# A change to a kernel

A Trainium2 kernel in Tile. Each change is traced through the code before it is run; then its result is given, and at the end why.

## The inputs

From the reference program:

~~~python
D_MODEL = 2048
BATCH = 1
SEQ = 256
DEPTH = 1
GRID_W = 64
CTX_LEN = 256
NORM_EPS = 1e-6
RW_HEADS = 16
RW_HEAD_DIM = 64
RW_WIDTH = RW_HEADS * RW_HEAD_DIM
RW_DECAY_RANK = 96
RW_ICLR_RANK = 96
RW_GATE_RANK = 64
RW_GN_EPS = 64e-5
RW_COLS = 3 * RW_WIDTH + 2 * RW_DECAY_RANK + 2 * RW_ICLR_RANK + RW_GATE_RANK
RW_SPLITS = (RW_WIDTH, 2 * RW_WIDTH, 3 * RW_WIDTH, 3 * RW_WIDTH + 2 * RW_DECAY_RANK,
             3 * RW_WIDTH + 2 * RW_DECAY_RANK + 2 * RW_ICLR_RANK)
GDN_HEADS = 8
GDN_HEAD_DIM = 128
GDN_WIDTH = GDN_HEADS * GDN_HEAD_DIM
GDN_CONV = 5
GDN_CHUNK = 64
GDN_CONV_COLS = 3 * GDN_WIDTH
GDN_AB_COLS = 4 * GDN_HEADS
GATE_COLS = 2 * D_MODEL
IN_SPLITS = (RW_COLS, RW_COLS + GDN_CONV_COLS, RW_COLS + GDN_CONV_COLS + GDN_WIDTH,
             RW_COLS + GDN_CONV_COLS + GDN_WIDTH + GDN_AB_COLS)
N_IN = IN_SPLITS[-1] + GATE_COLS
FFN_HIDDEN = -(-8 * D_MODEL // (3 * 256)) * 256
kernel_name = 'hybrid_rwkv7_gdn_dit_block'
~~~

The reference program's inputs, by name, type and shape:

~~~text
x: float32 [1, 256, 2048]
c: float32 [1, 2048]
ctx: float32 [1, 256, 2048]
c_ctx: float32 [2048]
w_ada: float32 [1, 2048, 12288]
b_ada: float32 [1, 12288]
norm1_w: float32 [1, 2048]
w_in: float32 [1, 2048, 11744]
rw_mu: float32 [1, 3520]
rw_w0: float32 [1, 2, 1024]
rw_w2: float32 [1, 2, 96, 1024]
rw_a0: float32 [1, 2, 1024]
rw_a2: float32 [1, 2, 96, 1024]
rw_g2: float32 [1, 64, 1024]
rw_k_k: float32 [1, 1024]
rw_k_a: float32 [1, 1024]
rw_r_k: float32 [1, 16, 64]
rw_ln_w: float32 [1, 1024]
rw_ln_b: float32 [1, 1024]
gdn_conv_w: float32 [1, 5, 3072]
gdn_a_log: float32 [1, 2, 8]
gdn_dt_bias: float32 [1, 2, 8]
gdn_norm_w: float32 [1, 128]
merge_p_a: float32 [1, 1024, 2048]
merge_p_b: float32 [1, 1024, 2048]
w_out: float32 [1, 2048, 2048]
norm2_w: float32 [1, 2048]
ffn_w_gate_up: float32 [1, 2048, 11264]
ffn_w_down: float32 [1, 5632, 2048]
final_norm_w: float32 [2048]
~~~

## The kernel

This version passes the check below. Parts that the changes do not touch are left out, as marked.

~~~python
import itertools
from contextlib import ExitStack
import numpy as np
import concourse.bacc as bacc
import concourse.bass as bass
import concourse.tile as tile
from concourse import mybir
from concourse.bass_utils import run_bass_kernel_spmd
F32 = mybir.dt.float32
F32R = mybir.dt.float32r
AF = mybir.ActivationFunctionType
ALU = mybir.AluOpType
PSUM = bass.MemoryType.PSUM
DRAM = bass.MemoryType.DRAM
P = 128
D = 2048
KT = D // P
T = 256
HID = 5632
NH = HID // P
NPAIR = 8
NGH = 8
DECAY = 0.6065306597126334
GATES_A, GATES_B = ((6, 3, 0, 2, 3, 3, 1, 3), (3, 0, 0, 0, 0, 2, 6, 8))
LAT = dict(dma=2.4, hop=0.3, own=0.1, grp=32, crank=-1, cg=4, turn=0.13)
LNEXP = "natural_log_exp_and_others"
SIGM = "sigmoid_and_others"
UNIT = 64 * 64 + 64
_C = {}
# ... lines 30 to 35 left out
NC_COLS = _n
_P = {}
# ... lines 38 to 43 left out
NP_COLS = _n
def const_array():
    c = np.zeros((P, NC_COLS), np.float32)
    def put(name, a):
        lo, hi = _C[name]
        c[:, lo:hi] = np.asarray(a, np.float32).reshape(P, hi - lo)
# ... lines 50 to 57 left out
    same = (i % 16)[:, None] == np.arange(16)[None]
# ... lines 59 to 68 left out
class Places:
    def __init__(self, pool, arena, *tags):
        self.pool, self.slots, at = pool, {}, 0
        for tag, n, bufs in tags:
            self.slots[tag] = itertools.cycle([arena[:, at + n * i:at + n * i + n] for i in range(bufs)])
            at += n * bufs
    def tile(self, shape, dtype, tag=None, name=None, bufs=1):
        tag = tag or name
        if tag not in self.slots:
            return self.pool.tile(shape, dtype, tag=tag, name=name, bufs=bufs)
        t = next(self.slots[tag])[:, :int(np.prod(shape[1:]))]
        ax = "abcd"[:len(shape) - 1]
        return t.rearrange(f"p ({' '.join(ax)}) -> p {' '.join(ax)}", **dict(zip(ax, shape[1:])))
HOP = LAT['hop']
class Op:
    def __init__(self, lane, cost, call, kind=None):
        self.lane, self.cost, self.call, self.kind = lane, cost, call, kind
class Lane:
    def __init__(self, engine, fixed, each, own, psum=0.0):
        self.engine, self.fixed, self.each, self.own, self.psum = engine, fixed, each, own, psum
    def __getattr__(self, name):
        def op(out, *a, **k):
            if name == "preload_act_table_set":
                return Op(self, 1.3, lambda: self.engine.preload_act_table_set(out))
            if name == "dma_start":
                return Op(self, 0.6 if self.each > 0.002 else 0.33, lambda: self.engine.dma_start(out, *a))
            n = int(np.prod(out.shape[1:]))
            kind = "full"
            if name == "transpose" and len(a) == 2:
                cost = 0.109
            elif name == "matmul":
                rows, m = a[0].shape[0], out.shape[0]
                if a[0].dtype == F32R:
                    cost, kind = 0.0035 + 0.000448 * n, "split"
                elif rows <= 64 and m <= 64:
                    cost, kind = 0.026 if rows < 64 else max(0.06, 0.05 + 0.00015 * n), (rows, m)
                elif m <= 64:
                    cost, kind = 0.085 if m == 64 else 0.12, (rows, m)
                else:
                    cost = (0.0054 + 0.00167 * n) * (1.22 if rows == 96 else 1)
            else:
                psum = a and getattr(a[0], "tensor", None) is not None and "PSum" in type(a[0].tensor).__name__
                cost = (self.psum if psum else self.fixed) + self.each * n
                if name == "tensor_tensor_scan":
                    cost *= 1.9
                elif name == "scalar_tensor_tensor" and not psum:
                    cost *= 1.2
            return Op(self, cost, lambda: getattr(self.engine, name)(out, *a, **k), kind)
        return op
class Loads:
    def __init__(self, queue):
        self.queue, self.free = queue, 0.0
    def __call__(self, out, src, slow=1.0):
        self.queue.dma_start(out, src)
        cost = int(np.prod(out.shape)) * 4 / 360e3 * slow
        self.free = max(self.free, weave.now) + cost
        return self.free + LAT["dma"] - weave.now
class Issued(Loads):
    def __call__(self, out, src, slow=1.0):
        yield self.queue.dma_start(out, src)
        cost = int(np.prod(out.shape)) * 4 / 360e3 * slow
        self.free = max(self.free, weave.now) + cost
        return self.free + LAT["dma"] - weave.now
class Banks:
    def __init__(self, pool, tag, n):
        self.pool, self.tag, self.free = pool, tag, [0.0] * n
    def tile(self):
        return self.pool.tile([P, 512], F32, tag=self.tag, name=self.tag)
class Weave:
    def __init__(self):
        self.work, self.free, self.done, self.now, self.kind = [], {}, {}, 0.0, "split"
    def add(self, rank, gen, at=None):
        now = self.now
        w = [rank, gen, None, now if at is None else at, None, None]
        self.work.append(w)
        self.step(w, None)
        self.now = now
# ... lines 146 to 160 left out
    def there(self, w):
        x = w[5]
        if isinstance(x, tuple) and isinstance(x[0], Banks):
            return len(x[0].free) >= len(x)
        return bool(x.free) if isinstance(x, Banks) else x in self.done
    def take(self, w):
        x = w[5]
        w[5] = None
        if isinstance(x, tuple) and isinstance(x[0], Banks):
            w[3] = max([w[3]] + [b.free.pop(0) for b in x])
            return [b.tile() for b in x]
        if isinstance(x, Banks):
            w[3] = max(w[3], x.free.pop(0))
            return x.tile()
        w[3] = max(w[3], self.done[x] + HOP)
    def ready(self, *name):
        self.done[name] = self.now
    def release(self, banks):
        banks.free.append(self.now)
# ... lines 180 to 220 left out
def emit(ctx: ExitStack, tc, A, out, dbg=None):
    nc = tc.nc
    V, S, G, Q = nc.vector, nc.scalar, nc.gpsimd, nc.sync
    E = nc.tensor
    global weave
    weave = Weave()
    dq = Loads(Q)
    e, v, s = Lane(E, 0.0, 0.0, 0.0), Lane(V, 0.07, 0.00104, LAT["own"], 0.13), Lane(S, 0.09, 0.00086, LAT["own"], 0.165)
    g = Lane(G, 0.06, 0.0024, LAT["own"])
    aq = Issued(s)
    ent = ctx.enter_context
    cst = ent(tc.tile_pool(name="cst", bufs=1))
    wp = ent(tc.tile_pool(name="wp", bufs=2))
    pmm = ent(tc.tile_pool(name="pmm", bufs=3, space=PSUM))
    pa = ent(tc.tile_pool(name="pa", bufs=2, space=PSUM))
    pi = ent(tc.tile_pool(name="pi", bufs=1, space=PSUM))
    psq = ent(tc.tile_pool(name="psq", bufs=2, space=PSUM))
    dpool = ent(tc.tile_pool(name="dpool", bufs=1, space=DRAM))
    C = cst.tile([P, NC_COLS], F32, name="C")
    Q.dma_start(C, A["consts"])
    PR = cst.tile([P, NP_COLS], F32, name="PR")
    Q.dma_start(PR, A["prm"])
    def c_(name):
        return C[:, _C[name][0]:_C[name][1]]
    def p_(name, i=None, rows=P):
        lo, hi = _P[name]
        if i is None:
            return PR[:rows, lo:hi]
        return PR[:rows, lo + i:lo + i + 1]
# ... lines 250 to 256 left out
    mmb, pab, pib, psb = Banks(pmm, "mm", 3), Banks(pa, "pa", 2), Banks(pi, "pi", 1), Banks(psq, "s", 2)
    def pst(pool, tag, shape=None):
        return pool.tile([P, 512], F32, tag=tag, name=tag)
    mod = cst.tile([P, 96], F32, name="mod")
    NMU = 29
    om = cst.tile([P, NMU], F32, name="om")
    mq = cst.tile([P, NMU, 4], F32, name="mq")
    mc = cst.tile([P, NMU, 2], F32, name="mc")
# ... lines 265 to 270 left out
    omka = cst.tile([P, 8], F32, name="omka")
    V.tensor_scalar(omka, p_("ka"), -1.0, 1.0, ALU.mult, ALU.add)
    scanm = cst.tile([P, 512], mybir.dt.bfloat16, name="scanm")
    V.memset(scanm, 1.0)
    zero = cst.tile([P, 130], F32, name="zero")
# ... lines 276 to 279 left out
    def load_w(src, M, nk, kchunk=8, ks=0, into=None):
# ... lines 281 to 283 left out
        for k0, k1 in zip([ks] + ends, ends):
            n = k1 - k0
            if into is None:
                raw = wpool[0].tile([P, 8, P], F32, tag="wraw", name="wraw", bufs=wbufs[0])
                hi = wpool[0].tile([P, 8, P], F32R, tag="whi", name="whi", bufs=wbufs[1])
                lo = wpool[0].tile([P, 8, P], F32R, tag="wlo", name="wlo", bufs=wbufs[2])
            else:
                raw = into[2].tile([P, 8, P], F32, tag="wr", name="wr")
# ... lines 292 to 302 left out
    def gemm(ps, wt, X, n, first=True, last=True):
        Xh, Xl = X
        for i, (k, hi, lo) in enumerate(wt):
            E.matmul(ps, hi, Xh[:, k, :n], start=first and i == 0, stop=False)
            E.matmul(ps, hi, Xl[:, k, :n], start=False, stop=False)
            E.matmul(ps, lo, Xh[:, k, :n], start=False, stop=last and i == len(wt) - 1)
    def split(hi, lo, src):
        S.copy(hi, src)
        V.tensor_sub(lo, src, hi.bitcast(F32))
    hx_ctx = ExitStack()
    hx = hx_ctx.enter_context(tc.tile_pool(name="hx", bufs=1, side="right"))
    H2 = (hx.tile([P, KT, 2, T], F32R, name="hxh"), hx.tile([P, KT, 2, T], F32R, name="hxl"))
    HX = tuple(t.rearrange("p k a t -> p k (a t)") for t in H2)
    def rms_scale(pool, parts, n, name):
        ps = pst(pa, "pa")
        for i, sq in enumerate(parts):
            E.matmul(ps[:, :n], ones, sq, start=i == 0, stop=i == len(parts) - 1)
        r = pool.tile([P, n], F32, tag=name, name=name)
        S.activation(r, ps[:, :n], AF.Ln, bias=eps, scale=1.0 / D)
        S.activation(r, r, AF.Exp, scale=-0.5)
        return r
    def square_sum(pool, src, acc, first):
        sq = pool.tile([P, T], F32, tag="sq", name="sq", bufs=3)
        S.activation(acc if first else sq, src, AF.Square)
        return sq
    ck = cst.tile([P, KT, 2], F32, name="ck")
    Q.dma_start(ck, A["ck"])
    S.activation(ck, ck, AF.Silu)
    scr = [dpool.tile([2 * 8 * 2 * UNIT], F32, name=f"scr{i}") for i in range(2)]
    tscr = [dpool.tile([2 * 8 * 2 * UNIT], F32, name=f"tscr{i}") for i in range(2)]
    NE = 8
    with tc.tile_pool(name="p0", bufs=1) as p0, \
            tc.manual_schedule(engines={mybir.EngineType.PE, mybir.EngineType.DVE, mybir.EngineType.Activation,
                                        mybir.EngineType.SP}):
        modc = p0.tile([P, 32], F32, name="modc")
        xt = p0.tile([P, KT, T], F32, name="xt")
        ct = p0.tile([P, KT, T], F32, name="ct")
        ckr = p0.tile([P, KT, 2, 16], F32, name="ckr")
        low = [pst(pi, "pi"), pst(pmm, "mm"), pst(psq, "s"), pst(psq, "s"), pst(pmm, "mm"), pst(pa, "pa")]
        LOWS = ((0, P, 512), (P, P, 512), (2 * P, P, 512), (3 * P, 96, 512), (480, P, 512), (608, P, T))
        NL = 736
        aws, lws = {}, {}
        def load_ada(e, c):
            w = aws[e, c] = p0.tile([P, 4, 4, P], F32, tag="aw", name="aw", bufs=6)
            Q.dma_start(w, A["ada_first"][e, :, 4 * c:4 * c + 4])
        def load_low(e):
            lws[e] = [wp.tile([P, 8, P], F32, tag="wraw", name="wraw", bufs=3).rearrange("p k m -> p (k m)")[:, :NL]
                      for _ in range(2)]
            for k in range(2):
                Q.dma_start(lws[e][k], A["w_low"][e, :, k])
# ... lines 353 to 359 left out
        ps = pst(pa, "pa")
        for k in range(KT):
            sq = p0.tile([P, 2, T], F32, tag="sq", name="sq", bufs=2)
# ... lines 363 to 365 left out
        rs = p0.tile([P, 2, T], F32, name="rs")
        S.preload_act_table_set(LNEXP)
        S.activation(rs.rearrange("p a t -> p (a t)"), ps, AF.Ln, bias=eps, scale=1.0 / D)
        S.activation(rs, rs, AF.Exp, scale=-0.5)
        s1 = p0.tile([P, 2, 16], F32, name="s1")
        def ada_part(ps, e, c):
            for i in range(4):
                k = 4 * c + i
                for g in range(4):
                    E.matmul(ps[32 * g:32 * g + 32, 0:P], ckr[:, k].rearrange("p a b -> p (a b)"), aws[e, c][:, i, g],
                             start=k == 0, stop=k == KT - 1)
        def rows_of(e, ps, between):
            rows = p0.tile([P, 2, T], F32, tag="sq", name="rows", bufs=2)[:, 0, 0:P]
# ... lines 379 to 396 left out
        def low_split(e):
            res = []
            for k in range(2):
                pool = p0 if e % 2 else wp
                hi, lo = (pool.tile([P, 8, P] if pool is wp else [P, NL], F32R, tag=f"{t}{k}" if pool is p0 else t, name=t,
                                    bufs=1 if pool is p0 else 2) for t in ("whi", "wlo"))
                if pool is wp:
                    hi, lo = (t.rearrange("p k m -> p (k m)")[:, :NL] for t in (hi, lo))
                S.copy(hi, lws[e][k])
                V.tensor_sub(lo, lws[e][k], hi.bitcast(F32))
                res.append((hi, lo))
            return res
        def low_products(e, w):
            for ps, (o, m, n) in zip(low, LOWS):
                for k in range(2):
                    gemm(ps[:m, :n], [(2 * e + k, w[k][0][:, o:o + m], w[k][1][:, o:o + m])], HX, n,
                         e == 0 and k == 0, e == NE - 1 and k == 1)
                yield
        before = None
# ... lines 416 to 435 left out
        for t in tscr:
            Q.dma_start(t.rearrange("(p a n) -> p a n", p=P, a=8), zero.unsqueeze(1).to_broadcast([P, 8, 130]))
    def shift(ps, M, j, dst, ctx_part=True):
        n = 512 if ctx_part else T
        yield s.activation(dst[:M, :n], ps[:M, :n], AF.Identity, scale=om[:M, j:j + 1])
        pg = ps[:M, 0:T].rearrange("p (r w) -> p r w", w=64)
        dg = dst[:M, 0:T].rearrange("p (r w) -> p r w", w=64)
        def add(o, i, sc):
            return v.scalar_tensor_tensor(o, i, sc, o, ALU.mult, ALU.add)
# ... lines 445 to 448 left out
        if ctx_part:
            yield add(dst[:M, T + 1:512], ps[:M, T:511], mc[:M, j, 0:1])
            yield add(dst[:M, T:511], ps[:M, T + 1:512], mc[:M, j, 1:2])
    def blocks(t, n):
        a = t[0:16]
        return bass.AP(a.tensor, a.offset, [[1040, n], [64, 16], [1, 16]])
    def unit_rows(t, h, u0, nu):
        a = t[0:16]
        return bass.AP(a.tensor, a.offset + (2 * u0 + h) * UNIT, [[64, 64], [2 * UNIT, nu], [1, 64]])
    def invert(pool, Lt, parts, nu, which, full, fill):
        h2 = nu // 2
        late = 0.0 if nu == 16 else 1.2
        sl, tl = scr[which], tscr[which]
        T0 = pool.tile([P, nu, 64], F32, tag="iv0", name="T0")
        Tx = pool.tile([P, nu, 64], F32, tag="ivx", name="Tx", bufs=2)
        us = (slice(0, h2), slice(h2, nu))
        flip = T0[:, us[0]]
        for h in range(2):
            r = slice(64 * h, 64 * h + 64)
            for u0, ap in parts(h, 0):
                yield v.transpose(flip[r, u0:u0 + ap.shape[1], :], ap)
            w = yield from aq(unit_rows(sl, h, 0, h2), flip[r], 2)
            for u0, ap in parts(h, 1):
                w = yield from aq(unit_rows(sl, h, h2 + u0, ap.shape[1]), ap, 2)
        yield w + late
        nb = nu * 8
        xt = pool.tile([P, 512], F32, tag="XT", name="XT")
        X, TT = (xt[:, i:i + 256].rearrange("p (a b) -> p a b", a=16) for i in (0, 256))
        w = yield from aq(X[:nb], blocks(sl, nb), 2)
        yield fill.memset(TT, 0.0)
        yield fill.memset(xt[:, 256::17], 1.0)
        yield w + late
        prod = pool.tile([P, 64], F32, tag="prod", name="prod")
        for j in range(15):
            n, m = 15 - j, j + 1
            pr = prod[:nb, :n * m].rearrange("p (i c) -> p i c", c=m)
            yield v.tensor_mul(pr, X[:nb, j + 1:, j:j + 1].to_broadcast([nb, n, m]),
                               TT[:nb, j:j + 1, :m].to_broadcast([nb, n, m]))
            yield v.tensor_add(TT[:nb, j + 1:, :m], TT[:nb, j + 1:, :m], pr)
        yield (yield from aq(blocks(tl, nb), TT[:nb], 2))
        for h in range(2):
            r = slice(64 * h, 64 * h + 64)
            yield from aq(T0[r, us[0]], unit_rows(tl, h, 0, h2), 2)
            w = yield from aq(Tx[r, us[1]], unit_rows(tl, h, h2, h2), 2)
        yield w + late
        yield v.transpose(Tx[:, us[0]], T0[:, us[0]])
        yield v.transpose(T0[:, us[1]], Tx[:, us[1]])
        def N_(h, u):
            return T0[64 * h:64 * h + 64, u, :]
        def Nt_(h, u):
            return Tx[64 * h:64 * h + 64, u, :]
        fours = [(h, u, 32 * b, slice(64 * h + 32 * b, 64 * h + 32 * b + 32)) for u in range(nu) for h in range(2) for b in range(2)]
        Qm = xt[:, :16 * nu].rearrange("p (u c) -> p u c", c=16)
        ps = yield pib
        pv = ps[:, 0:32 * nu].rearrange("p (k u c) -> p k u c", k=2, c=16)
        yield [e.matmul(pv[r, 0, u], Lt(h, u)[b:b + 32, b:b + 32], T0[r, u, b + 16 * (u // h2):b + 16 * (u // h2) + 16],
# ... lines 505 to 514 left out
        quads = []
# ... lines 516 to 521 left out
        def out(t, d, h, ps, low):
            rows = slice(64 * h + 32 * d, 64 * h + 32 * d + 32) if low else slice(64 * h + 32 - 32 * d, 64 * h + 64 - 32 * d)
            cols = slice(32 - 32 * d, 64 - 32 * d) if low else slice(32 * d, 32 * d + 32)
            return (s.copy if h else v.tensor_copy)(t[rows, us[d], cols],
                                                    ps[rows, 0:32 * h2].rearrange("p (i c) -> p i c", c=32))
        ps = yield pib
        yield [e.matmul(ps[dst, 32 * i:32 * i + 32], Lt(h, u)[cs, cd], T0[src, u, cs], start=True, stop=True)
               for i, h, u, src, dst, cs, cd in quads]
        qo = pool.tile([P, h2, 32], F32, tag="ivo", name="qo")
        yield v.tensor_copy(qo, ps[:, 0:32 * h2].rearrange("p (i c) -> p i c", c=32))
        yield [e.matmul(ps[src, 32 * i:32 * i + 32], qo[dst, i, :], Tx[dst, u, cd], start=True, stop=True)
               for i, h, u, src, dst, cs, cd in quads]
        for h in range(2):
            yield [out(Tx, d, h, ps, True) for d in range(2)]
        weave.release(pib)
        if full:
            ps = yield pib
            yield [e.matmul(ps[dst, 32 * i:32 * i + 32], Tx[dst, u, cd], qo[dst, i, :], start=True, stop=True)
                   for i, h, u, src, dst, cs, cd in quads]
            for h in range(2):
                yield [out(T0, d, h, ps, False) for d in range(2)]
            weave.release(pib)
        return N_, Nt_, Tx
    oad = dpool.tile([8, P, T], F32, name="oad")
    abd = dpool.tile([4, 32, P], F32, name="abd")
    gtok = cst.tile([P, 4, 16], F32, name="gtok")
    btok = cst.tile([P, 4, 16], F32, name="btok")
    egc = cst.tile([P, 4, 16], F32, name="egc")
    eta = cst.tile([P, 4, 16], F32, name="eta")
    egl = cst.tile([P, 4, 16], F32, name="egl")
    sgd_ = dpool.tile([8, P, 4, 512], F32, name="sgd_")
    arp = ent(tc.tile_pool(name="arp", bufs=1))
    arena = arp.tile([P, 9544], F32, name="arena")
# ... lines 555 to 558 left out
    rs = rk_ctx.enter_context(tc.tile_pool(name="rs", bufs=1, reuse_waits="tile"))
    def c3(t):
        return t.rearrange("p (c t) -> p c t", t=64)
    rpool = rs
    rs = Places(rs, arena, *rplaces)
    half = (slice(0, 64), slice(64, 128))
    pr = [{} for _ in range(NPAIR)]
    def turn(src, g0, ng, put):
        ps = yield pab
        yield [e.transpose(ps[:, P * g:P * g + P], src[:, P * (g0 + g):P * (g0 + g) + P], ident) for g in range(ng)]
        for j in range(2):
            yield [put(j, i, ps[half[i], 0:P * ng].rearrange("p (g k) -> p g k", k=P)[:, :, 64 * j:64 * j + 64])
                   for i in range(2)]
        weave.release(pab)
# ... lines 573 to 575 left out
    sgd = rs.tile([64, T], F32, tag="sgd", name="sgd")
    def lowrank_out(p, j, ps, so):
        yield s.activation(so, ps, AF.Sigmoid, bias=p_("w0" if j < 2 else "a0", 8 * (j % 2) + p))
        weave.release(psb)
        yield s.dma_start(sgd_[p, :, j], so)
        yield 2.5
        if j == 3:
            weave.ready("lowrank", p)
    def lowrank():
        yield s.preload_act_table_set(SIGM)
        lin = rs.tile([P, 2, 8, 2, 64], F32, tag="KB", name="lin", bufs=2).rearrange("p a b c d -> p (a b c d)")[:96].rearrange("p (j t) -> p j t", j=4)
        raw = rs.tile([P, 4, 64], F32, tag="Y", name="raw").rearrange("p a b -> p (a b)")[:64]
        ab = rs.tile([P, 512], F32, tag="XT", name="ab")[:32]
# ... lines 589 to 598 left out
        out = [rs.tile([P, 8, 2, 64], F32, tag=f"VX{i}", name="lo").rearrange("p a b c -> p (a b c)") for i in range(2)]
        out = [t[:, n:n + 512] for t in out for n in (0, 512)]
        for p in range(NPAIR):
# ... lines 602 to 606 left out
            if p % 2 == 0:
                w = wp.tile([P, 8, P], F32, tag="wraw", name="wraw", bufs=3)
# ... lines 609 to 613 left out
    def prepare(p):
# ... lines 615 to 617 left out
        k = rs.tile([P, 512], F32, tag="k", name="k")
# ... lines 619 to 622 left out
        r = rs.tile([P, T], F32, tag="r", name="r")
# ... lines 624 to 629 left out
        kk = rs.tile([P, 512], F32, tag="kkn", name="kkn")
        yield s.activation(kk, k, AF.Square, scale=p_("kk", p))
        ps = yield pab
        yield e.matmul(ps, bd64, kk, start=True, stop=True)
        inv = rs.tile([P, 512], F32, tag="t1", name="inv")
        yield s.activation(inv, ps, AF.Ln, bias=eps)
        weave.release(pab)
        yield s.activation(inv, inv, AF.Exp, scale=-0.5)
        yield v.scalar_tensor_tensor(kk, k, p_("kk", p), inv, ALU.mult, ALU.mult)
        for d in range(2):
            if p:
                yield "grams", p - 1, d
            sg = rs.tile([P, 512], F32, tag="sg", name="sg")
            dq(sg, sgd_[p, :, d, :])
            ic = rs.tile([P, 512], F32, tag="ic", name="ic", bufs=2)
            yield dq(ic, sgd_[p, :, 2 + d, :])
            cs = sg
            ei = rs.tile([P, 8, 65], F32, tag="ei", name="ei")
# ... lines 648 to 656 left out
            en = rs.tile([P, 512], F32, tag="t1", name="en")
            yield s.activation(en, cs, AF.Exp, scale=DECAY)
            if not d:
# ... lines 660 to 663 left out
                o["et"] = et = rs.tile([P, 16], F32, tag="et", name="et", bufs=3)
                o["LT"] = rs.tile([P, 2, 8, 64], F32, tag="LT", name="LT", bufs=2)
            yield v.tensor_copy(et[:, 8 * d:8 * d + 8].unsqueeze(2), end)
            la = o["la", d] = rs.tile([P, 4, 2, P], F32, tag=f"LAl{d}", name="LAl", bufs=3)
            lc = o["lc", d] = rs.tile([P, 4, 2, 64], F32, tag=f"LAc{d}", name="LAc", bufs=3)
# ... lines 669 to 672 left out
            kd = rs.tile([P, 512], F32, tag=f"kd{d}", name="kd")
            yield v.tensor_scalar(kd, ic, p_("ka", p), omka[:, p:p + 1], ALU.mult, ALU.add)
            yield v.tensor_mul(kd, kd, k)
            if d == 0:
                if p > 2:
                    yield "out", p - 3
                o["kb"] = kb = rs.tile([P, T], F32, tag="bon", name="bon", bufs=3)
# ... lines 680 to 691 left out
    def grams(p, d):
        o = pr[p]
        yield "prepared", p, d
        LT, la, lc, ic, kt = o["LT"], o["la", d], o["lc", d], o["ic", d], o["kt", d]
        def m4(a, b, rows):
            return rmask[rows, d, a:b].unsqueeze(1).to_broadcast([64 if rows != slice(0, P) else P, 4, b - a])
        p1, p2 = yield pab, pab
# ... lines 699 to 707 left out
        p1, p2 = yield pab, pab
        yield [e.matmul(ps[h if src is ic else half[1 - j], P * c:P * c + P], src[h, 64 * c:64 * c + 64], la[h, c, j, :],
                             start=True, stop=True) for c in range(4) for ps, src in ((p1, ic), (p2, kt)) for j, h in enumerate(half)]
        pv = p1.rearrange("p (c t) -> p c t", t=P)
# ... lines 712 to 718 left out
        if d == 0:
            o["Pm"] = rs.tile([P, 2, 4, 64], F32, tag="Pm", name="Pm", bufs=3)
        yield v.tensor_mul(o["Pm"][:, d], pv[:, :, 64:P], m4(64, P, slice(0, P)))
        weave.release(pab)
        if d == 0:
            if p > 1:
                yield "scan", p - 2
            o["KB"] = rs.tile([P, 2, 8, 2, 64], F32, tag="KB", name="KB", bufs=2)
        else:
            yield "grams", p, 0
        KB = o["KB"]
        yield from turn(ic, 0, 4, lambda j, i, w: s.copy(KB[half[j], d, i::2, j, :], w))
        yield from turn(kt, 0, 4, lambda j, i, w: s.copy(KB[half[1 - j], d, i::2, j, :], w))
        weave.ready("grams", p, d)
    def inverse(p):
        o = pr[p]
        for d in range(2):
            yield "LT", p, d
        if p:
            yield "inverse", p - 1
        LT = o["LT"]
        _, o["Tt"], _ = yield from invert(rs, lambda h, u: LT[64 * h:64 * h + 64, u // 8, u % 8, :],
                                          lambda h, d: [(0, LT[64 * h:64 * h + 64, d])], 16, p % 2, False, g)
        weave.ready("inverse", p)
    def values(p):
        o = pr[p]
        yield "vgemm", p
        o["v"] = val = rs.tile([P, 512], F32, tag="v", name="v")
        yield from shift(o["vps"], P, 16 + p, val)
        weave.release(mmb)
        yield "keys", p
        bon = o["kb"]
        ps = yield pab
        yield e.matmul(ps[:, :T], bd64, bon, start=True, stop=True)
        yield v.scalar_tensor_tensor(bon, ps[:, :T], 0.5, val[:, 0:T], ALU.mult, ALU.mult)
        weave.release(pab)
        weave.ready("values", p)
    def scan(p):
# ... lines 757 to 760 left out
        VX = []
        for i, g0 in enumerate((2, 0)):
            vx = rs.tile([P, 8, 2, 64], F32, tag=f"VX{i}", name="VX")
            yield from turn(o["v"], g0, 2, lambda j, i, w: s.copy(
                vx.rearrange("p (d c) s k -> p d c s k", d=2)[half[1 - j], :, i::2, j, :],
                w.unsqueeze(1).to_broadcast([64, 2, 2, 64])))
            VX.append(vx)
        weave.ready("turned", p)
        yield "inverse", p
        for d in range(2):
            yield "grams", p, d
        LAl, LAc, KB, Pm, Tt, et = [o["la", d] for d in range(2)], [o["lc", d] for d in range(2)], o["KB"], o["Pm"], o["Tt"], o["et"]
        Y = rs.tile([P, 4, 64], F32, tag="Y", name="Y")
        for n in range(8):
            m = n % 4
            vx, la = (VX[0], LAc) if n < 4 else (VX[1], LAl)
            cm = (m, 3 - m)
            cs_ = tuple(c + 4 * (n < 4) for c in cm)
            both = slice(m, 8 - m, 7 - 2 * m)
            dh = [(d, j, h) for d in range(2) for j, h in enumerate(half)]
            ps = yield psb
            ops = []
            for d, j, h in dh:
                w = slice(0, P) if n else half[1 - j]
                ops.append(e.matmul(ps[h, 64 * d:64 * d + 64], la[d][w, cm[d], j, 0:64], vx[w, 4 * d + cm[d], j, :],
                                    start=True, stop=True))
            yield ops
            R1 = rs.tile([P, 2, 64], F32, tag="R1", name="R1")
            yield s.copy(R1.rearrange("p d t -> p (d t)"), ps[:, 0:P])
            yield [e.matmul(ps[h, P + 64 * d:P + 64 * d + 64], Tt(j, 8 * d + cs_[d]), R1[h, d, :], start=True, stop=True)
                   for d, j, h in dh]
            acc = yield psb
            ops = []
            if 0 < n < 7:
                for j, h in enumerate(half):
                    ops.append(e.matmul(c3(acc[h, 0:P]), ident[h, h], vx[h, both, j, :], start=True, stop=False))
            if n >= 4:
                for d, j, h in dh:
                    ops.append(e.matmul(acc[h, P + 64 * d:P + 64 * d + 64], vx[:, 4 * d + cm[d], j, :],
                                        la[d][:, cm[d], j, 64:P], start=n == 7 and d == 0, stop=False))
            if ops:
                yield ops
            for j, h in enumerate(half):
                yield s.copy(vx[h, both, j, :], c3(ps[h, P:2 * P]))
            weave.release(psb)
            ops = []
            if n < 7:
                for d, j, h in dh:
                    ops.append(e.matmul(acc[h, 64 * d:64 * d + 64], KB[:, d, cs_[d], j, :], vx[:, 4 * d + cm[d], j, :],
                                        start=n == 0 and d == 0, stop=n < 4 and d == 1))
            if n >= 4:
                for d, j, h in dh:
                    ops.append(e.matmul(acc[h, P + 64 * d:P + 64 * d + 64], vx[h, 4 * d + cm[d], j, :], Pm[h, d, cm[d], :],
                                        start=False, stop=d == 1))
            yield ops
            if n < 7:
# ... lines 817 to 831 left out
        g2 = rs.tile([P, P], F32, tag="gate", name="g2")[:64]
        Q.dma_start(g2, A["g2"][:, P * p:P * p + P])
        ps = yield pab
        yield e.matmul(ps[:, T:], g2, sgd, start=True, stop=True)
        gate = rs.tile([P, T], F32, tag="y3", name="gate")
# ... lines 837 to 839 left out
        y2 = rs.tile([P, T], F32, tag="y2", name="y2")
# ... lines 841 to 844 left out
        yield s.activation(y2, y2, AF.Exp, scale=-0.5)
# ... lines 846 to 853 left out
    gts_ = dpool.tile([40, P, T], F32, name="gts_")
    gate_next = iter(range(40))
    def gate_out(pool, j, ps):
        g = pool.tile([P, T], F32, tag="gt", name="gt")
        yield s.copy(g, ps[:, :T])
        weave.release(mmb)
        Q.dma_start(gts_[j], g)
    def cast(src, i):
        raws = []
        for c in range(2):
            raw = wp.tile([P, 8, P], F32, tag="wraw", name="wraw", bufs=3)
            raws.append((raw, weave.now + dq(raw, src[:, 8 * c:8 * c + 8, :])))
        for c, (raw, at) in enumerate(raws):
# ... lines 867 to 869 left out
            hi, lo = (wp.tile([P, 8, P], F32R, tag=t, name=t) for t in ("whi", "wlo"))
# ... lines 871 to 891 left out
        def choose():
            for i, (what, p, need) in enumerate(todo):
                if need is None or weave.done.get(need, 1e9) <= weave.now:
                    return todo.pop(i)[:2]
        def source(what, p):
            return A["w128"][48 + p if what == "g" else 3 * p + "kvr".index(what) if what in "kvr" else 24 + 3 * p + "KVQ".index(what)]
# ... lines 898 to 937 left out
    class Shared:
        def __init__(self):
            self.arena = Places(None, arena, *gplaces)
        def tile(self, shape, dtype, tag=None, name=None, bufs=1):
            tag = tag or name
            if tag not in shared:
                return self.arena.tile(shape, dtype, tag=tag, name=name)
            own, n, bufs = shared[tag]
            t = rpool.tile(first[own], F32, tag=own, name=name, bufs=bufs)
            if len(first[own]) > 2:
                ax = "abcd"[:len(first[own]) - 1]
                t = t.rearrange(f"p {' '.join(ax)} -> p ({' '.join(ax)})")
            ax = "abcd"[:len(shape) - 1]
            t = t[:, :int(np.prod(shape[1:]))]
            return t.rearrange(f"p ({' '.join(ax)}) -> p {' '.join(ax)}", **dict(zip(ax, shape[1:])))
    gs = Shared()
    hd = [{} for _ in range(NGH)]
    nbtok = cst.tile([P, 4, 16], F32, name="nbtok")
    al = cst.tile([P, 1], F32, name="al")
    ob = gs.tile([P, 8, T], F32, name="ob")
    gorder = ([2, 3, 0, 1], [3, 2, 1, 0])
    TF = []
    def begin():
# ... lines 961 to 963 left out
        l2s = gs.tile([P, 512], F32, tag="l2s", name="sc")
        sp, bet, t0, t1 = (l2s[:, i:i + P] for i in range(0, 512, P))
        t2 = gs.tile([P, 512], F32, tag="gm", name="t2")[:, 0:P]
        yield dq(sp, abd.rearrange("b r t -> (b r) t"))
        yield s.activation(bet, sp, AF.Sigmoid)
        yield s.activation(sp, sp, AF.Identity, bias=p_("dtb"))
        yield s.preload_act_table_set(LNEXP)
        yield s.activation(t0, sp, AF.Abs)
        yield s.activation(t0, t0, AF.Exp, scale=-1.0)
# ... lines 973 to 984 left out
        ps = yield pab
# ... lines 986 to 1003 left out
        for i in range(2):
            tf = gs.tile([P, 8, P], F32, name=f"TF{i}")
            yield g.memset(tf, 0.0)
            TF.append(tf)
        weave.ready("places")
    def conv(ps, j, dst, n):
        w = lambda t: p_("conv", 5 * j + t)
        yield s.activation(dst[:, 0:T * n], ps[:, 0:T * n], AF.Identity, scale=w(2))
        pv = ps[:, 0:T * n].rearrange("p (s t) -> p s t", s=n)
# ... lines 1013 to 1021 left out
    def l2n(t, n, scale=1.0):
        sq = gs.tile([P, 512], F32, tag="l2s", name="l2s")
        yield s.activation(sq[:, :n], t[:, :n], AF.Square)
        ps = yield pab
        yield e.matmul(ps[:, :n], ones, sq[:, :n], start=True, stop=True)
        yield s.activation(sq[:, :n], ps[:, :n], AF.Ln, bias=eps)
        weave.release(pab)
        yield s.activation(sq[:, :n], sq[:, :n], AF.Exp, scale=-0.5)
        yield v.scalar_tensor_tensor(t[:, :n], t[:, :n], scale, sq[:, :n], ALU.mult, ALU.mult)
    def features(h):
# ... lines 1032 to 1038 left out
        kvq = gs.tile([P, 1280], F32, tag="kvq", name="kvq")
# ... lines 1040 to 1048 left out
    def tokens(h):
# ... lines 1050 to 1055 left out
        o["keg"] = keg = gs.tile([P, 2, 4, P], F32, tag="keg", name="keg")
        o["kta"] = kta = gs.tile([P, 2, 4, P], F32, tag="kta", name="kta")
        o["vt"] = vt = gs.tile([P, 4, P], F32, tag="vt", name="gvt")
        ps = yield pab
# ... lines 1060 to 1062 left out
        ps = yield pab
# ... lines 1064 to 1071 left out
    def decays(h):
# ... lines 1073 to 1078 left out
        for d in range(2):
            col = 8 * d + h
            gm = gs.tile([P, 4, P], F32, tag="gm", name="gm")
# ... lines 1082 to 1086 left out
            ed = gs.tile([P, 4, P], F32, tag=f"Ed{d}", name="Ed")
# ... lines 1088 to 1091 left out
            if d == 0:
# ... lines 1093 to 1096 left out
                o["Qe"] = gs.tile([P, 2, T], F32, tag="Qe", name="Qe")
            ps = yield pab
            yield e.matmul(ps[:, :T], ones, gf[:, 0:T], start=True, stop=True)
            eq = gs.tile([P, T], F32, tag="eq", name="eq")
# ... lines 1101 to 1104 left out
    def head_grams(h):
# ... lines 1106 to 1110 left out
        o["LT"] = LT = gs.tile([P, 8, P], F32, tag="LTg", name="LT")
        o["PT"] = PT = gs.tile([P, 2, 2, P], F32, tag=f"PT{h % 2}", name="PT")
# ... lines 1113 to 1126 left out
    def head_inverse(h):
# ... lines 1128 to 1134 left out
        LT = o["LT"]
# ... lines 1136 to 1145 left out
        ps = yield pib
        yield [f for b in range(4) for f in
               (e.matmul(ps[64:128, 64 * b:64 * b + 64], LT[0:64, b, 64:128], N64(0, b), start=True, stop=True),
                e.matmul(ps[0:64, 64 * b:64 * b + 64], LT[64:128, 4 + b, 0:64], N64(1, 4 + b), start=True, stop=True))]
        q3 = gs.tile([P, 4, 64], F32, tag="q3", name="q3")
        yield v.tensor_copy(q3.rearrange("p b c -> p (b c)"), ps[:, 0:T])
        yield [f for b in range(4) for f in
               (e.matmul(ps[0:64, T + 64 * b:T + 64 * b + 64], q3[64:128, b, :], T64(1, b), start=True, stop=True),
                e.matmul(ps[64:128, T + 64 * b:T + 64 * b + 64], q3[0:64, b, :], T64(0, 4 + b), start=True, stop=True))]
# ... lines 1155 to 1158 left out
    def head_scan(h):
# ... lines 1160 to 1167 left out
        NW = gs.tile([P, 2, 4, P], F32, tag="NW", name="NW")
# ... lines 1169 to 1175 left out
        O = gs.tile([P, 2, P], F32, tag="O", name="O")
        St = None
        for n in range(4):
# ... lines 1179 to 1183 left out
            Vn = gs.tile([P, 2, P], F32, tag="Vn", name="Vn")
# ... lines 1185 to 1187 left out
            if n < 3:
                ps = yield psb
                yield [e.matmul(ps[:, P * d:P * d + P], kta[:, d, bs[d], :], Vn[:, d, :], start=True, stop=True) for d in range(2)]
                Sn = gs.tile([P, 2, P], F32, tag=f"St{n % 2}", name="St")
# ... lines 1192 to 1213 left out
        y2 = gs.tile([P, T], F32, tag="gy2", name="gy2")
        yield s.activation(y2, Of, AF.Square)
        ps = yield psb
# ... lines 1217 to 1219 left out
        yield s.activation(y2, y2, AF.Exp, scale=-0.5)
# ... lines 1221 to 1225 left out
    def ada_rest():
        yield ("places",)
        yield "out", NPAIR - 1
        kb = [gs.tile([P, 2, 1024], F32, tag="aw", name="aw") for _ in range(2)]
        acc, ws = kb[0][:, 0], [kb[0][:, 1], kb[1][:, 0], kb[1][:, 1]]
        arow = gs.tile([P, T], F32, tag="arow", name="arow")
# ... lines 1232 to 1267 left out
    def merge_rows():
        for n in ("gram", "tok", "decay"):
            yield n, NGH - 1
        Q.dma_start(rows, oad.rearrange("k p t -> p k t"))
# ... lines 1272 to 1287 left out
        weave.tensor = e
# ... lines 1289 to 1293 left out
    adp = ad_ctx.enter_context(tc.tile_pool(name="adp", bufs=1, reuse_waits="tile"))
    def scale2():
        for b in (4, 5):
            acc = adp.tile([P, 1024], F32, tag="acc", name="acc")
            for k in range(KT):
                w = adp.tile([P, 1024], F32, tag="aw", name="aw", bufs=3)
# ... lines 1300 to 1304 left out
                if k == KT - 1:
# ... lines 1306 to 1308 left out
                    arow = adp.tile([P, T], F32, tag="arow", name="arow")
# ... lines 1310 to 1318 left out
    gp = gates_ctx.enter_context(tc.tile_pool(name="gp", bufs=1, reuse_waits="tile", side="right"))
    PA = gp.tile([P, KT, T], F32, name="PA")
    Oa = (gp.tile([P, 8, T], F32R, name="oah"), gp.tile([P, 8, T], F32R, name="oal"))
    for i in range(8):
        split(Oa[0][:, i, :], Oa[1][:, i, :], rows[:, i, :])
    gts = gp.tile([P, 32, T], F32, name="gts")
# ... lines 1325 to 1327 left out
        ps = pst(pmm, "mm")
# ... lines 1329 to 1335 left out
    x1 = x1p.tile([P, KT, T], F32, name="x1")
    ssum = x1p.tile([P, T], F32, name="ssum")
# ... lines 1338 to 1341 left out
    mp = m_ctx.enter_context(tc.tile_pool(name="mp", bufs=1, reuse_waits="tile"))
    M = (mp.tile([P, KT, T], F32R, name="mh"), mp.tile([P, KT, T], F32R, name="ml"))
    for j in range(KT):
        ps = pst(pmm, "mm")
        gemm(ps[:, 0:T], load_w(A["pb"][j], P, 8), Oa, T)
        G.tensor_mul(PA[:, j], PA[:, j], gts[:, j])
        m = x1p.tile([P, T], F32, tag="m", name="m")
# ... lines 1349 to 1354 left out
    zap = ent(tc.tile_pool(name="zap", bufs=1, reuse_waits="tile", side="right"))
    W4 = zap.tile([P, 2, 4, KT, P], F32R, tag="za", name="w4")
# ... lines 1357 to 1359 left out
        ps = pst(pmm, "mm")
# ... lines 1361 to 1365 left out
        for _ in itertools.islice(scale_next, 1):
# ... lines 1367 to 1372 left out
    with tc.tile_pool(name="fp", bufs=1, reuse_waits="tile") as fp:
        Hf = (fp.tile([P, KT, T], F32R, name="hfh"), fp.tile([P, KT, T], F32R, name="hfl"))
        s2 = x1p.tile([P, 16], F32, name="s2")
        V.scalar_tensor_tensor(s2, mod[:, 64:80], 1.0, p_("n2"), ALU.add, ALU.mult)
        for k in range(KT):
            hb = x1p.tile([P, T], F32, tag="hb", name="hb")
# ... lines 1379 to 1387 left out
        Z = (zap.tile([P, 2, 32, T], F32R, tag="za", name="za"), fp.tile([P, 2, NH - 32, T], F32R, name="zb"))
        cb = x1p.tile([P, 4, 512], F32, name="cb")
        Q.dma_start(cb, A["cvec"].partition_broadcast(P).rearrange("p (a d) -> p a d", a=4))
        graw = x1p.tile([P, 16, 4], F32, name="graw")
        for j in range(NH):
# ... lines 1393 to 1398 left out
            g = fp.tile([P, T], F32, tag="g", name="g", bufs=2)
# ... lines 1400 to 1404 left out
            if 2 <= j < 34:
                for a in range(2):
                    c = (j - 2) // 2
                    i = 2 * (j % 2) + a
                    w = fp.tile([P, 512], F32, tag="aw", name="aw", bufs=3)
# ... lines 1410 to 1431 left out
def layouts(x, c, ctx, c_ctx, w_ada, b_ada, norm1_w, w_in, rw_mu, rw_w0, rw_w2, rw_a0, rw_a2,
# ... lines 1433 to 1436 left out
    def tok(a):
        return np.ascontiguousarray(np.asarray(a, f).T.reshape(KT, P, T).transpose(1, 0, 2))
    def cols(w, idx, m=P):
        w = np.asarray(w, f)
        K = w.shape[0]
        out = np.empty((len(idx), P, K // P, m), f)
        for i, s in enumerate(idx):
            out[i] = w[:, s:s + m].reshape(K // P, P, m).transpose(1, 0, 2)
        return out
    def pp(a):
        return np.asarray(a, f).reshape(-1, P).T
    A = {}
    A["consts"] = const_array()
    prm = np.zeros((P, NP_COLS), f)
    def put(name, a):
        lo, hi = _P[name]
        a = np.asarray(a, f)
        prm[:a.shape[0], lo:hi] = a
# ... lines 1455 to 1471 left out
    for name, a in (("alog", gdn_a_log), ("dtb", gdn_dt_bias)):
        put(name, np.tile(np.pad(np.asarray(a[0], f).reshape(16, 1), ((0, 16), (0, 0))), (4, 1)))
# ... lines 1474 to 1507 left out
def kernel(**inputs):
    arrays = layouts(**{k: np.asarray(v) for k, v in inputs.items()})
    nc = bacc.Bacc("TRN2", target_bir_lowering=False, num_devices=1, dynamic_dma_scratch_size=1024)
    A = {k: nc.dram_tensor(k, a.shape, F32, kind="ExternalInput").ap() for k, a in arrays.items()}
    out = nc.dram_tensor("out", (P, KT, T), F32, kind="ExternalOutput").ap()
    with tile.TileContext(nc, schedule_with_timeline_sim=True) as tc, ExitStack() as ctx:
        emit(ctx, tc, A, out)
    r = run_bass_kernel_spmd(nc, [arrays], core_ids=[0])
    o = r.results[0]["out"]
    return np.ascontiguousarray(o.transpose(1, 0, 2).reshape(D, T).T).reshape(1, T, D)
~~~

## The check

Each version is built for the chip and then run in the instruction-level simulator with its race detector on. The run must end, and the outputs must be finite and agree with the reference within bounds. A version can fail by a data race, a semaphore race, a deadlock, NaN or inf, wrong values, a read of memory that it has not written, or a refusal by the build. The simulator fills memory that was never written with NaN and refuses most reads of bytes that still belong to an earlier tile. Tile gives a tile its slot at its first write; tiles of one tag take their slots in the order in which the code first writes them, while other ready work may be reordered; a deadlock over slots is found when the kernel is built.

## Change 1, to the kernel above

~~~diff
--- before.py
+++ after.py
@@ -91,7 +91,7 @@
             if name == "preload_act_table_set":
                 return Op(self, 1.3, lambda: self.engine.preload_act_table_set(out))
             if name == "dma_start":
-                return Op(self, 0.6 if self.each > 0.002 else 0.33, lambda: self.engine.dma_start(out, *a))
+                return Op(self, 0.6 if self.each > 0.002 else 0.06, lambda: self.engine.dma_start(out, *a))
             n = int(np.prod(out.shape[1:]))
             kind = "full"
             if name == "transpose" and len(a) == 2:
@@ -120,12 +120,6 @@
         self.queue, self.free = queue, 0.0
     def __call__(self, out, src, slow=1.0):
         self.queue.dma_start(out, src)
-        cost = int(np.prod(out.shape)) * 4 / 360e3 * slow
-        self.free = max(self.free, weave.now) + cost
-        return self.free + LAT["dma"] - weave.now
-class Issued(Loads):
-    def __call__(self, out, src, slow=1.0):
-        yield self.queue.dma_start(out, src)
         cost = int(np.prod(out.shape)) * 4 / 360e3 * slow
         self.free = max(self.free, weave.now) + cost
         return self.free + LAT["dma"] - weave.now
@@ -227,7 +221,6 @@
     dq = Loads(Q)
     e, v, s = Lane(E, 0.0, 0.0, 0.0), Lane(V, 0.07, 0.00104, LAT["own"], 0.13), Lane(S, 0.09, 0.00086, LAT["own"], 0.165)
     g = Lane(G, 0.06, 0.0024, LAT["own"])
-    aq = Issued(s)
     ent = ctx.enter_context
     cst = ent(tc.tile_pool(name="cst", bufs=1))
     wp = ent(tc.tile_pool(name="wp", bufs=2))
@@ -467,14 +460,14 @@
             r = slice(64 * h, 64 * h + 64)
             for u0, ap in parts(h, 0):
                 yield v.transpose(flip[r, u0:u0 + ap.shape[1], :], ap)
-            w = yield from aq(unit_rows(sl, h, 0, h2), flip[r], 2)
+            w = dq(unit_rows(sl, h, 0, h2), flip[r], 2)
             for u0, ap in parts(h, 1):
-                w = yield from aq(unit_rows(sl, h, h2 + u0, ap.shape[1]), ap, 2)
+                w = dq(unit_rows(sl, h, h2 + u0, ap.shape[1]), ap, 2)
         yield w + late
         nb = nu * 8
         xt = pool.tile([P, 512], F32, tag="XT", name="XT")
         X, TT = (xt[:, i:i + 256].rearrange("p (a b) -> p a b", a=16) for i in (0, 256))
-        w = yield from aq(X[:nb], blocks(sl, nb), 2)
+        w = dq(X[:nb], blocks(sl, nb), 2)
         yield fill.memset(TT, 0.0)
         yield fill.memset(xt[:, 256::17], 1.0)
         yield w + late
@@ -485,11 +478,11 @@
             yield v.tensor_mul(pr, X[:nb, j + 1:, j:j + 1].to_broadcast([nb, n, m]),
                                TT[:nb, j:j + 1, :m].to_broadcast([nb, n, m]))
             yield v.tensor_add(TT[:nb, j + 1:, :m], TT[:nb, j + 1:, :m], pr)
-        yield (yield from aq(blocks(tl, nb), TT[:nb], 2))
+        yield dq(blocks(tl, nb), TT[:nb], 2)
         for h in range(2):
             r = slice(64 * h, 64 * h + 64)
-            yield from aq(T0[r, us[0]], unit_rows(tl, h, 0, h2), 2)
-            w = yield from aq(Tx[r, us[1]], unit_rows(tl, h, h2, h2), 2)
+            dq(T0[r, us[0]], unit_rows(tl, h, 0, h2), 2)
+            w = dq(Tx[r, us[1]], unit_rows(tl, h, h2, h2), 2)
         yield w + late
         yield v.transpose(Tx[:, us[0]], T0[:, us[0]])
         yield v.transpose(T0[:, us[1]], Tx[:, us[1]])
@@ -529,18 +522,18 @@
                for i, h, u, src, dst, cs, cd in quads]
         qo = pool.tile([P, h2, 32], F32, tag="ivo", name="qo")
         yield v.tensor_copy(qo, ps[:, 0:32 * h2].rearrange("p (i c) -> p i c", c=32))
-        yield [e.matmul(ps[src, 32 * i:32 * i + 32], qo[dst, i, :], Tx[dst, u, cd], start=True, stop=True)
+        if full:
+            yield [e.matmul(ps[src, 32 * i:32 * i + 32], qo[dst, i, :], Tx[dst, u, cd], start=True, stop=True)
+                   for i, h, u, src, dst, cs, cd in quads]
+            for h in range(2):
+                yield [out(Tx, d, h, ps, True) for d in range(2)]
+            weave.release(pib)
+            ps = yield pib
+        yield [e.matmul(ps[dst, 32 * i:32 * i + 32], Tx[dst, u, cd], qo[dst, i, :], start=True, stop=True)
                for i, h, u, src, dst, cs, cd in quads]
         for h in range(2):
-            yield [out(Tx, d, h, ps, True) for d in range(2)]
+            yield [out(T0, d, h, ps, False) for d in range(2)]
         weave.release(pib)
-        if full:
-            ps = yield pib
-            yield [e.matmul(ps[dst, 32 * i:32 * i + 32], Tx[dst, u, cd], qo[dst, i, :], start=True, stop=True)
-                   for i, h, u, src, dst, cs, cd in quads]
-            for h in range(2):
-                yield [out(T0, d, h, ps, False) for d in range(2)]
-            weave.release(pib)
         return N_, Nt_, Tx
     oad = dpool.tile([8, P, T], F32, name="oad")
     abd = dpool.tile([4, 32, P], F32, name="abd")
@@ -737,8 +730,35 @@
         if p:
             yield "inverse", p - 1
         LT = o["LT"]
-        _, o["Tt"], _ = yield from invert(rs, lambda h, u: LT[64 * h:64 * h + 64, u // 8, u % 8, :],
-                                          lambda h, d: [(0, LT[64 * h:64 * h + 64, d])], 16, p % 2, False, g)
+        N, _, _ = yield from invert(rs, lambda h, u: LT[64 * h:64 * h + 64, u // 8, u % 8, :],
+                                    lambda h, d: [(0, LT[64 * h:64 * h + 64, d])], 16, p % 2, False, g)
+        for d in range(2):
+            yield "grams", p, d
+        KB, Pm = o["KB"], o["Pm"]
+        p0, p1 = yield pab, pab
+        pm = yield pib
+        ops = []
+        for d, ps in enumerate((p0, p1)):
+            same = [(c, j) for c in (0, 4) for j in range(2)]
+            cross = [(c, j) for c in (1, 2, 3, 5, 6, 7) for j in range(2)]
+            near = [e.matmul(ps[half[j], 64 * c:64 * c + 64], N(j, 8 * d + c), KB[half[j], d, c, j, :], start=True, stop=True)
+                    for c, j in same]
+            near += [e.matmul(pm[half[j], T * d + 64 * c:T * d + 64 * c + 64], N(j, 8 * d + c), Pm[half[j], d, c, :],
+                              start=True, stop=True) for c in range(4) for j in range(2)]
+            far = [e.matmul(ps[half[1 - j], 64 * c:64 * c + 64], N(j, 8 * d + c), KB[half[j], d, c, j, :], start=True, stop=True)
+                   for c, j in cross]
+            for i in range(0, 12, 2):
+                ops += near[i:i + 2] + far[i:i + 2]
+        yield ops
+        for d, ps in enumerate((p0, p1)):
+            pv = c3(ps)
+            yield [f for j in range(2) for f in
+                   (s.copy(KB[half[j], d, 0::4, j, :], pv[half[j], 0::4]),
+                    s.copy(KB[half[j], d, :, j, :].rearrange("p (a b) k -> p a b k", b=4)[:, :, 1:],
+                           pv[half[1 - j]].rearrange("p (a b) k -> p a b k", b=4)[:, :, 1:]))]
+            weave.release(pab)
+        yield v.tensor_copy(Pm.rearrange("p d c k -> p (d c k)"), pm)
+        weave.release(pib)
         weave.ready("inverse", p)
     def values(p):
         o = pr[p]
@@ -769,7 +789,7 @@
         yield "inverse", p
         for d in range(2):
             yield "grams", p, d
-        LAl, LAc, KB, Pm, Tt, et = [o["la", d] for d in range(2)], [o["lc", d] for d in range(2)], o["KB"], o["Pm"], o["Tt"], o["et"]
+        LAl, LAc, KB, Pm, et = [o["la", d] for d in range(2)], [o["lc", d] for d in range(2)], o["KB"], o["Pm"], o["et"]
         Y = rs.tile([P, 4, 64], F32, tag="Y", name="Y")
         for n in range(8):
             m = n % 4
@@ -785,10 +805,6 @@
                 ops.append(e.matmul(ps[h, 64 * d:64 * d + 64], la[d][w, cm[d], j, 0:64], vx[w, 4 * d + cm[d], j, :],
                                     start=True, stop=True))
             yield ops
-            R1 = rs.tile([P, 2, 64], F32, tag="R1", name="R1")
-            yield s.copy(R1.rearrange("p d t -> p (d t)"), ps[:, 0:P])
-            yield [e.matmul(ps[h, P + 64 * d:P + 64 * d + 64], Tt(j, 8 * d + cs_[d]), R1[h, d, :], start=True, stop=True)
-                   for d, j, h in dh]
             acc = yield psb
             ops = []
             if 0 < n < 7:
@@ -801,7 +817,7 @@
             if ops:
                 yield ops
             for j, h in enumerate(half):
-                yield s.copy(vx[h, both, j, :], c3(ps[h, P:2 * P]))
+                yield s.copy(vx[h, both, j, :], c3(ps[h, 0:P]))
             weave.release(psb)
             ops = []
             if n < 7:
~~~

### Trace

1. The hunks, in order.
- The `dma_start` cost estimate goes from 0.33 to 0.06. This touches the weave's trace order only.
- Class `Issued` and `aq = Issued(s)` are removed.
- In `invert`, every `aq` DMA (`sl`, `tl`, `X`, `TT`, `T0`, `Tx`) becomes `dq`, on the Sync queue.
- The tail of `invert` swaps: the `Tx` completion runs only if `full`, and the `T0` completion always runs. Both use bank `pib`.
- `inverse` takes `N` instead of `Tt`, waits for `grams`, takes two `pab` banks and `pib`, multiplies `N` with `KB` and `Pm`, and copies the results back.
- `scan` loses `Tt`, `R1` and the second product; `vx` is copied from `ps[h, 0:P]`.

2. The DMA move. The transfers are plain fp32 copies with no cast and no transpose, so the Sync queue can issue them. `dq(...)` returns a delay, and `yield dq(...)` is a delay yield like `yield w + late`. The scratch `sl` and `tl` come from `dpool.tile`, so the write through `unit_rows` and the read through `blocks` name the same pool tile and Tile draws that edge; queue order is not relied on. The `yield`s that vanish carried weave timing, not semaphores.

3. The tail of `invert`. For `full` true the sequence is unchanged: `Tx` product, release, new `ps = yield pib`, `T0` product, release. For `full` false only the `T0` product runs, in the bank that produced `qo`. It writes `ps[dst, ...]` after `v.tensor_copy(qo, ps[:, ...])` has read it; it reads `qo`, so it follows that copy. Its operand `Tx[dst, u, cd]` is a diagonal block. Does skipping the `Tx` step starve it? `out(Tx, d, h, ps, True)` writes rows `64h+32d..` with columns `32-32d..`: d=0 gives rows 0-31, columns 32-63, an off-diagonal block. The `T0` product does not need it. `pib` is taken once and released once on this path.

4. The algebra. Before, `vx[h] = Tt.T @ R1`, with `Tt.T` equal to `N`. The state update was `KB.T @ vx`, whose half-j part is `KB.T @ N @ R1 = (N.T @ KB).T @ R1`. The new `matmul(..., N(j,u), KB[half[j], ...])` computes `N.T @ KB`. The output term was `vx.T @ Pm = R1.T @ N.T @ Pm`, and the new `Pm` is `N.T @ Pm`. `grams` writes `KB[half[j], d, i::2, j, :]` from `ic`, the part on the same partitions as the `vx[h, both, j]` copy. The unit index agrees: `8 * d + cs_[d]` before, `8 * d + c` with KB index c now; for `Pm`, n>=4 gives `cs_ = cm`, so `8 * d + c` with c in 0..3. `c3(ps[h, 0:P])` has the same (d, t) layout as the old columns P..2P, and the first matmuls write `ps[h, 64d:64d+64]` for all d and j. Whether left-out lines of `scan` read `vx` expecting the multiplied value cannot be told.

5. Coverage of the new PSUM writes. In `ps`, `same` writes columns 0-63 and 256-319 on `half[j]`; `cross` writes c = 1,2,3,5,6,7 on `half[1-j]`. All 128 x 512 elements are written. The copies read `pv[half[j], 0::4]` and `pv[half[1-j]]...[:, :, 1:]`, which are c = 1,2,3,5,6,7, matching shapes [64,2,64] and [64,2,3,64]. `pm` gets columns `256d + 64c`, d=0 gives 0-255, d=1 gives 256-511, both halves; `Pm` flattens to 2*4*64 = 512. Each matmul has `start=True, stop=True`, so nothing accumulates and cleared bits lose no data. The cross-half scalar copy starts at partitions 0 or 64, with fp32 out of PSUM.

6. Row tiles within a bank and quadrant. The operands `N(j,u) = T0[64j:64j+64]` and `KB[half[j]]` start at partition 64j, so the row tile is 64j. The Trainium skill, TensorE: Matmul & The Clock Gate, states that the row position follows the operands' start partition and that matmuls on different row groups run concurrently, starting a few nanoseconds apart. `near` has 4 + 8 = 12 entries and `far` has 12. The issue order for d=0, as (row tile, bank, partitions):
- i=0: near c=0 j=0 (0, p0, 0-63); near c=0 j=1 (64, p0, 64-127); far c=1 j=0 (0, p0, 64-127); far c=1 j=1 (64, p0, 0-63).
- i=2: near c=4 j=0 (0, p0, 0-63); near c=4 j=1 (64, p0, 64-127); far c=2 j=0 (0, p0, 64-127); far c=2 j=1 (64, p0, 0-63).
- i=4 to 10: two near into `pm` (row 0 to 0-63, row 64 to 64-127), then far into p0.

Do two different row tiles meet in one bank and quadrant? The second and third matmuls do: row tile 64 writes p0 partitions 64-127, columns 0-63, and the very next, row tile 0, writes p0 partitions 64-127, columns 64-127. The fourth and fifth do the same on partitions 0-63, and the sixth and seventh again. They are neighbours in one `yield ops`, with different bytes. Tile gives two TensorE instructions queue order only, which does not suffice across row tiles. The Trainium skill, PSUM — Partial Sum Buffer, states that two TensorE writes from different row tiles of one tiling mode into one bank and quadrant collide, raising error 1004 at 4 or more fp32 columns; here there are 64. The same pattern repeats in p1 for d=1, for every p.

7. Is it closed elsewhere? `pm` is safe: `half[j]` always receives row tile 64j. From i=4 on, consecutive far pairs also keep one row tile per half. The old `Tt` product wrote `ps[h]` from rows h alone. In `head_inverse` the opposite-row second product into one bank waits on `q3`, copied from that bank; the new block has no such read between near and far. How `step` and `run` emit a list is left out; the printed lines add no wait.

8. Slots and weave waits. `inverse(p)` now waits for `grams p`, which waits for `scan p-2`, which needs `inverse p-2`; no cycle. It takes two `pab` banks together, then holds them while waiting for the single `pib`; it releases two `pab` and one `pib`. A holder of `pib` that waits for `pab` is not in the printed lines. `KB` has bufs=2 and `Pm` bufs=3; both are written in `grams` before `inverse` reads them. SBUF use falls by `R1`.

9. Weighing. Values, coverage and slots hold on the printed lines. The fault found is the unordered pair in step 6, present in the issue order on every schedule and first met in `inverse(0)`, bank p0, partitions 64-127. A deadlock over `pab` and `pib` is only possible and rests on nothing printed. The forecast is a PSUM bank conflict between row tiles, reported as a data race.

Verdict before the run: it fails with a data race (chance of passing: 33 in 100).

### Result

The version failed with a data race.

~~~text
PsumBankConflict: PSUM bank conflict (core 0): PE WRITE(pa_2618) and the earlier PE WRITE(pa_2618) both use PSUM bank 3, partitions 64-95, and nothing orders them: the earlier instruction is PE instruction #1574 and engine PE is only synchronized with PE instructions through #1558. PSUM collision: two Tensor Engine matmuls from different row tiles (stationary operands at SBUF partitions 64 and 0, tiling mode 64x64) write the same PSUM bank quadrant (partitions 64-127 and 64-127) without ordering. The PE array runs different row tiles of one tiling mode concurrently; on trn2 this is NRT error 1004 (PSUM_COLLISION) at 4 or more fp32 columns per matmul and silently wrong sums at 1-2 columns.
Prior Instruction I-2635 :  PE Matmult wait:S[Activation_49]>=189 out=[dt.float32@pa_2618_set+32768:[[512, 64], [1, 64]]] in=[dt.float32@KB_2006_set+131136:[[2048, 64], [1, 64]], dt.float32@arena_1346_set+618568:[[9544, 64], [1, 64]]] start_tensor_calc=True stop_tensor_calc=True tile_size=(64, 64) tile_position=(64, 64) 
Current Instruction I-2636 :  PE Matmult out=[dt.float32@pa_2618_set+32832:[[512, 64], [1, 64]]] in=[dt.float32@KB_2006_set+128:[[2048, 64], [1, 64]], dt.float32@arena_1346_set+7816:[[9544, 64], [1, 64]]] start_tensor_calc=True stop_tensor_calc=True tile_size=(64, 64) tile_position=(0, 64) 
~~~

## Trying a fix

Step 6 found it: I-2635 is `near`, c=0, j=1, at tile position (64, 64); I-2636 is `far`, c=1, j=0, at (0, 64), both in pa_2618. The repair must give each half of that bank one row tile, so `far` and its copy use `half[j]`.

~~~diff
--- before.py
+++ after.py
@@ -746,5 +746,5 @@
             near += [e.matmul(pm[half[j], T * d + 64 * c:T * d + 64 * c + 64], N(j, 8 * d + c), Pm[half[j], d, c, :],
                               start=True, stop=True) for c in range(4) for j in range(2)]
-            far = [e.matmul(ps[half[1 - j], 64 * c:64 * c + 64], N(j, 8 * d + c), KB[half[j], d, c, j, :], start=True, stop=True)
+            far = [e.matmul(ps[half[j], 64 * c:64 * c + 64], N(j, 8 * d + c), KB[half[j], d, c, j, :], start=True, stop=True)
                    for c, j in cross]
             for i in range(0, 12, 2):
@@ -756,5 +756,5 @@
                    (s.copy(KB[half[j], d, 0::4, j, :], pv[half[j], 0::4]),
                     s.copy(KB[half[j], d, :, j, :].rearrange("p (a b) k -> p a b k", b=4)[:, :, 1:],
-                           pv[half[1 - j]].rearrange("p (a b) k -> p a b k", b=4)[:, :, 1:]))]
+                           pv[half[j]].rearrange("p (a b) k -> p a b k", b=4)[:, :, 1:]))]
             weave.release(pab)
         yield v.tensor_copy(Pm.rearrange("p d c k -> p (d c k)"), pm)
~~~

Row tile 0 now writes only partitions 0-63 of both banks and row tile 64 only 64-127, as in `pm`, so no quadrant meets two row tiles. Each half still receives c=0..7, and the copy reads the half that holds its result. Banks, slots and counts stay as they were. The remaining risk is a fault hidden by the first, in the shortened tail of `invert` or in left-out lines of `scan`; that is small. Chance of passing: 86 in 100.

The patched version passed the check.

The run confirms that the pair no longer meets, and that the copied values and the later lines pass in the simulator; the patched version was not run on a chip. The patch cures the fault and adds no wait. It is one repair and not the only one, as the try's "must" suggests: a wait between the two writes, or a bank of its own for each row tile, would also keep them apart. It gives up the cross placement: `far` no longer writes `half[1 - j]`, so the KB products use tile positions (0, 0) and (64, 64) only.

## Why change 1 failed

The rule comes from the Trainium skill, PSUM — Partial Sum Buffer: two TensorE writes from different row tiles of one tiling mode into one bank and quadrant must be ordered by software. Disjoint columns do not help, and queue order is not enough. Before the change, this product was the `Tt` product of `scan`, which wrote `ps[h, ...]` from rows `h` alone.

A chip would be harmed (not run): the skill page gives error 1004 from 4 fp32 columns per matmul, and these write 64.

The trace in hindsight. Step 6 decided it, and it holds.

Step 7 sets `head_inverse` beside the new block as a case that the wait on `q3` closes, but its row tiles need no such wait. Both products there write `ps[0:64]` from rows 64-127 and `ps[64:128]` from rows 0-63, so each half keeps one row tile.

Step 3's "`Tx[dst, u, cd]` is a diagonal block" rested on `quads`, which is left out. Steps 4 and 7 marked their left-out lines.

The patched version keeps the `dq` moves, the swapped `invert` tail, the `scan` edits and the `pab`/`pib` taking. The doubts on values and on deadlock in steps 4, 8 and 9 therefore close for the build and the simulator only.

To carry over. When a change packs matmuls of 64 rows or fewer into one PSUM bank, list for each matmul its operands' start partition and its output partitions. Each quadrant of the bank must receive only one row tile of a tiling mode unless a wait or an explicit drain separates the writes; disjoint columns do not protect them.
